# A change to a kernel

A Trainium2 kernel in raw Bass. Each change is traced through the code before it is run; then its result is given, and at the end why.

## The inputs

From the reference program:

~~~python
D_MODEL = 1024
BATCH = 1
SEQ = 1024
DEPTH = 1
GRID_W = 64
CTX_LEN = 256
N_HEADS = 8
N_KV_HEADS = 2
HEAD_DIM = 128
Q_PER_KV = N_HEADS // N_KV_HEADS
ATTN_WIDTH = N_HEADS * HEAD_DIM
KV_WIDTH = N_KV_HEADS * HEAD_DIM
WINDOW = 128
BLOCK = 128
ROPE_THETA = 10000.0
D_RNN = D_MODEL
N_LRU_BLOCKS = 16
LRU_BLOCK = D_RNN // N_LRU_BLOCKS
LRU_C = 8.0
LRU_CONV_W = 4
LRU_CONV_LEFT = 2
N_DIRS = 2
D_FF = 3 * D_MODEL
FFN_CONV_W = 3
N_MOD = 6
EPS = 1e-6
NEG_INF = -1e30
IN_SPLITS = (D_RNN, D_RNN, ATTN_WIDTH, KV_WIDTH, KV_WIDTH, D_MODEL, D_MODEL)
D_IN = sum(IN_SPLITS)
kernel_name = 'hybrid_rglru_swa_convffn_prefix_dit'
_drawn_inputs = setup_inputs
def setup_inputs(seed: int = 0) -> dict:
    key = jax.random.key(seed)
    ks = jax.random.split(key, 32)
    def nrm(k, shape, scale):
        return jax.random.normal(k, shape, jnp.float32) * scale
    u = jax.random.uniform(ks[14], (DEPTH, N_DIRS, D_RNN), jnp.float32, 0.9, 0.999)
    a0 = u ** (1.0 / LRU_C)
    return {
        'x': nrm(ks[0], (BATCH, SEQ, D_MODEL), 1.0),
        'c': nrm(ks[1], (BATCH, D_MODEL), 1.0),
        'ctx': nrm(ks[2], (BATCH, CTX_LEN, D_MODEL), 1.0),
        'c_ctx': nrm(ks[3], (D_MODEL,), 1.0),
        'w_mod': nrm(ks[4], (DEPTH, D_MODEL, N_MOD * D_MODEL), 0.5 * D_MODEL ** -0.5),
        'b_mod': nrm(ks[5], (DEPTH, N_MOD * D_MODEL), 0.02),
        'norm1_w': 1.0 + nrm(ks[6], (DEPTH, D_MODEL), 0.02),
        'w_in': nrm(ks[7], (DEPTH, D_MODEL, D_IN), D_MODEL ** -0.5),
        'lru_conv_w': nrm(ks[8], (DEPTH, LRU_CONV_W, D_RNN), LRU_CONV_W ** -0.5),
        'lru_conv_b': nrm(ks[9], (DEPTH, D_RNN), 0.02),
        'gate_a_w': nrm(ks[10], (DEPTH, N_DIRS, N_LRU_BLOCKS, LRU_BLOCK, LRU_BLOCK), LRU_BLOCK ** -0.5),
        'gate_a_b': nrm(ks[11], (DEPTH, N_DIRS, D_RNN), 0.02),
        'gate_x_w': nrm(ks[12], (DEPTH, N_DIRS, N_LRU_BLOCKS, LRU_BLOCK, LRU_BLOCK), LRU_BLOCK ** -0.5),
        'gate_x_b': nrm(ks[13], (DEPTH, N_DIRS, D_RNN), 0.02),
        'lru_lambda': jnp.log(a0) - jnp.log1p(-a0),
        'sink_logit': nrm(ks[15], (DEPTH, N_HEADS), 0.5),
        'w_o_rnn': nrm(ks[16], (DEPTH, D_RNN, D_MODEL), D_RNN ** -0.5),
        'w_o_attn': nrm(ks[17], (DEPTH, ATTN_WIDTH, D_MODEL), ATTN_WIDTH ** -0.5),
        'w_out': nrm(ks[18], (DEPTH, D_MODEL, D_MODEL), D_MODEL ** -0.5),
        'norm2_w': 1.0 + nrm(ks[19], (DEPTH, D_MODEL), 0.02),
        'w_up': nrm(ks[20], (DEPTH, D_MODEL, 2 * D_FF), D_MODEL ** -0.5),
        'ffn_conv_w': nrm(ks[21], (DEPTH, FFN_CONV_W, 2 * D_FF), FFN_CONV_W ** -0.5),
        'ffn_conv_b': nrm(ks[22], (DEPTH, 2 * D_FF), 0.02),
        'w_down': nrm(ks[23], (DEPTH, D_FF, D_MODEL), D_FF ** -0.5),
        'final_norm_w': 1.0 + nrm(ks[24], (D_MODEL,), 0.02),
    }
def setup_inputs(seed=0):
    import zlib
    import numpy as np
    out = dict(_drawn_inputs(seed))
    spreads = {}
    factors = {'ctx': 2.918,
     'norm1_w': 6.571,
     'gate_a_b': 21.744,
     'gate_x_b': 8.0,
     'sink_logit': 8.0,
     'norm2_w': 8.0,
     'ffn_conv_b': 8.0,
     'final_norm_w': 8.028}
    for name, (base, spread) in spreads.items():
        noise = np.random.default_rng([zlib.crc32(name.encode()), seed]).standard_normal(out[name].shape)
        drawn = base * np.exp(spread * noise) if base else spread * noise
        out[name] = __import__('jax').numpy.asarray(drawn.astype(out[name].dtype))
    for name, factor in factors.items():
        out[name] = (out[name] * factor).astype(out[name].dtype)
    return out
~~~

## The kernel

This version passes the check below. Parts that the changes do not touch are left out, as marked.

~~~python
import numpy as np
import concourse.bass as bass
from concourse import mybir
from contextlib import ExitStack
P = 128
D_MODEL, SEQ, CTX = 1024, 1024, 256
GRID_W, N_HEADS, HEAD_DIM, N_KV = 64, 8, 128, 2
Q_PER_KV = N_HEADS // N_KV
KV_WIDTH = N_KV * HEAD_DIM
D_FF = 3 * D_MODEL
LRU_C, N_MOD = 8.0, 6
EPS, NEG = 1e-6, -1e30
ROPE_THETA = 10000.0
KC = D_MODEL // P
XT = SEQ // P
TT = XT + CTX // P
ALL = CTX + SEQ
HALF = 512
FC = D_FF // P
KQ = KC // 2
# ... lines 21 to 55 left out
    before = np.where(k >= q, 0.0, NEG).astype(np.float32)
    after = np.where(k <= q, 0.0, NEG).astype(np.float32)
    return np.stack([before, after], 1)
def build(nc, D, out):
# ... lines 60 to 62 left out
    mult, add, sub = ALU.mult, ALU.add, ALU.subtract
    SCALE = float(HEAD_DIM) ** -0.5
    CONST = 16512
    RING = CONST + 5888
    HX = RING + 6 * 4096
    B = HX + 65536
    at = {}
    def sb(name, off, shape, dt=f32):
        at[name] = (off, off + (2 if dt == bf16 else 4) * int(np.prod(shape[1:])))
        assert at[name][1] <= 229368, name
        return nc.alloc_sbuf_tensor_at(name, shape, dt, offset=off)
# ... lines 74 to 79 left out
    ident = const("ident", [P, P])
    ones = const("ones", [P, P])
    pcol = const("pcol", [P, N_COL])
    msum = const("msum", [P, 2, 2, KC])
    mod = const("mod", [P, 2, 2, KC])
# ... lines 85 to 87 left out
    lru = const("lru", [P, 8, 2 * KC])
    decay = const("decay", [P, 2, 2 * KC])
    ss = const("ss", [P, TT])
    rms = const("rms", [P, TT])
    rstd0 = const("rstd0", [P, TT])
    sink = const("sink", [P, N_HEADS])
    nsink = const("nsink", [P, N_HEADS])
    epsc = const("epsc", [P, 1])
# ... lines 96 to 106 left out
    hx_hi = sb("hx_hi", HX, [P, KC, SEQ], f32r)
    hx_lo = sb("hx_lo", HX + 32768, [P, KC, SEQ], f32r)
    xraw = sb("xraw", HX + 32768, [P, KC, SEQ])
    xsq = sb("xsq", HX, [P, KC, SEQ])
    wmod_at = [(o, o + 4096) for o in (B, B + 8192, B + 16384, B + 24576, B + 49152, B + 57344, B + 65536, B + 73728)]
    wmod_at[3] = (B + 24576, B + 45056)
    wmod = [[sb(f"wmod{k}_{j}", wmod_at[k][j], [P, D_MODEL]) for j in range(2)] for k in range(KC)]
# ... lines 114 to 117 left out
    silu = [sb(f"silu{e}", B + 81920 + 4096 * e, [P, D_MODEL]) for e in range(2)]
    sgm = [sb(f"sgm{e}", B + 95232 + 4096 * e, [P, D_MODEL]) for e in range(2)]
    rstd_x = sb("rstd_x", B + 90112, [P, SEQ])
    rstd_c = sb("rstd_c", B + 94208, [P, CTX])
# ... lines 122 to 127 stand in the diff
    kout = [sb(f"kout{s}", B + 49152 + 8192 * s, [P, ALL]) for s in range(N_KV)]
    vx = sb("vx", B + 8192, [P, XT, KV_WIDTH])
    vctx = sb("vctx", B + 65536, [P, CTX // P, KV_WIDTH])
# ... lines 131 to 215 left out
    fnrow = sb("fnrow", HX + 32768, [P, D_MODEL])
    osq = sb("osq", HX + 36864, [P, D_MODEL])
    k_d = nc.dram_tensor("k_scratch", [N_KV, P, ALL], f32).ap()
    v_d = nc.dram_tensor("v_scratch", [P, TT, KV_WIDTH], f32).ap()
    in_rest = D["mod_rest"]
# ... lines 221 to 225 left out
    with ctx:
        acc = [ctx.enter_context(nc.psum_tensor(f"acc{s}", [P, SEQ], f32)) for s in range(2)]
        gp = ctx.enter_context(nc.psum_tensor("gp", [P, 4 * HALF], f32))
        names = """c_loaded par_loaded c_sig silu_ready lru_e lru_w consts_set sq_done x_root rstd_done xs_done
        mod_sum mod_add mod_ready hx_m_c hx_hi_c hx_lo_c hx_hi_x hx_lo_x kw_hi_s kw_ready k_full k_read c_sum c_root
        v_full v_read cx_full cx_read rc_full rc_read ctx_loaded late_loaded sq_pair row_loaded row_sig row_silu passed_act
        acc_full k_rope ksv_stored ctx_centre rest_acc rest_ready
# ... lines 233 to 251 stand in the diff
        AT = {name: count for name, (_, count) in LATER.items()}
        x_loaded = [ctx.enter_context(nc.semaphore(f"x_loaded{s}")) for s in range(KC)]
# ... lines 254 to 256 left out
        acc_read = [ctx.enter_context(nc.semaphore(f"acc_read{s}")) for s in range(2)]
# ... lines 258 to 273 left out
        def full(eng, a0, per=0, i=0):
            wait(eng, S["acc_full"], a0 + 1 + per * i)
        def slot_read(eng, a0, per=0, i=0):
            wait(eng, acc_read[a0 % 2], a0 // 2 + 1 + per // 2 * i)
# ... lines 278 to 329 left out
        def pt_bank(j):
            b = j % 3
            return acc[b // 2][:, HALF * (b % 2):HALF * (b % 2 + 1)]
        att_out = acc[1][:, HALF:SEQ]
        stat = [acc[A_ST2 % 2][:, HALF * h:HALF * (h + 1)] for h in range(2)]
        early_columns, late_columns = gp[:, HALF:HALF + 16], [gp[:, HALF * (2 + h):HALF * (2 + h) + 16] for h in range(2)]
        def block_base(n, u):
            if not isinstance(n, int) or 0 < n < XT - 1:
# ... lines 338 to 341 left out
        def _(sp):
            sp.dma_start(silu[0][:, :], D["c"].to_broadcast([P, D_MODEL])).then_inc(S["c_loaded"], 16)
            sp.dma_start(silu[1][:, :], D["c_ctx"].rearrange("(o n) -> o n", o=1).to_broadcast([P, D_MODEL])).then_inc(S["c_loaded"], 16)
            sp.dma_start(pcol[:, :], D["columns"]).then_inc(S["par_loaded"], 16)
# ... lines 346 to 351 stand in the diff
            load_mod(0)
            def load_w(src, n0, kc=KC, per=0, i=0):
# ... lines 354 to 356 left out
            w_in, w_or, w_oa, w_out, w_up = (D[n] for n in ("w_in", "w_o_rnn", "w_o_attn", "w_out", "w_up"))
            w_dn = D["w_down"]
# ... lines 359 to 366 left out
            for k in range(1, KC - 1):
                load_mod(k)
# ... lines 369 to 375 stand in the diff
                load_w(col(w_in, COL_R, n), W_RC + n)
            sp.wait_ge(S["mod_sum"], 2 * KC + 6)
            sp.dma_start(cosA[:, :], D["rope_cos"]).then_inc(S["rope_loaded"], 16)
            sp.dma_start(sinA[:, :], D["rope_sin"]).then_inc(S["rope_loaded"], 16)
            def load_gates(c, waits):
                if waits is not None:
                    wait(sp, S["g_ready"], waits)
                for b in range(2):
                    for q, name in ((0, "gate_a_w"), (2, "gate_x_w")):
                        src = D[name][0].rearrange("d n k m -> k n d m")
# ... lines 386 to 422 left out
            sp.dma_start(cosQ[:, :], D["rope_cos"]).then_inc(S["rope_loaded"], 16)
            sp.dma_start(sinQ[:, :], D["rope_sin"]).then_inc(S["rope_loaded"], 16)
            sp.dma_start(masks[:, :, :], D["masks"]).then_inc(S["late_loaded"], 16)
# ... lines 426 to 503 left out
            def up_step(e, i):
# ... lines 505 to 514 left out
                else:
                    for q in range(2):
                        sp.wait_ge(g_stored[q], GS_AT + 16 * (FC // 2 - 1))
                    for k in range(PK):
                        if k % 2 == 0:
                            sp.wait_ge(S["up_full"], AT["up_full"] + 7 * (NWP - 1) + k // 2 + 1)
# ... lines 521 to 525 left out
            sp.wait_ge(S["up_full"], AT["up_full"] + 7 * NWP)
            for m in range(4):
                sp.dma_start(x1t[m][:, :], x1_d[m]).then_inc(S["x1_loaded"], 16)
            store_row(FC - 1, 0)
            for m in range(4, KC):
                sp.dma_start(x1t[m][:, :], x1_d[m]).then_inc(S["x1_loaded"], 16)
            for q in range(PIECES):
# ... lines 533 to 548 left out
                else:
                    sp.dma_start(fnrow[:, :], D["final_norm_w"].rearrange("(o n) -> o n", o=1).to_broadcast([P, D_MODEL]))\
                        .then_inc(S["fn_loaded"], 16)
# ... lines 552 to 554 left out
            for e in range(2):
                sp.wait_ge(out_stored[e], 16 * XT // 2)
        @block.gpsimd
        def _(pool):
            def ones_of(k):
                return ones[:, :].rearrange("p (o n) -> p o n", o=1).to_broadcast([P, k, P])
            def split_w(n0, kc=KC, last_use=None, per=0, i=0):
                s = n0 % 2
                wait(pool, w_loaded[s], 16 * (n0 // 2 + 1) + 16 * (per // 2) * i)
                if last_use is not None:
                    full(pool, last_use, per, i)
# ... lines 566 to 569 left out
            nc.gpsimd.memset(ones[:, :], 1.0).then_inc(S["consts_set"], 1)
            nc.gpsimd.memset(epsc[:, :], EPS).then_inc(S["consts_set"], 1)
            def low_w(n):
# ... lines 573 to 578 stand in the diff
                pool.wait_ge(S["kw_hi_s"], s + 1)
                nc.gpsimd.tensor_tensor(kw_lo[s][:, :, :], kraw[s][:, :, :], kw_hi[s][:, :, :], sub).then_inc(S["kw_ready"], 1)
            pool.wait_ge(S["mod_sum"], 4 * KC)
# ... lines 582 to 688 left out
            def add_square(m):
                pool.wait_ge(S["sqx_done"], m + 1)
                if m == 0:
                    nc.gpsimd.tensor_scalar(ssum[:, :], sqb[:, :], 1.0, None, mult).then_inc(S["ssx_done"], 1)
                else:
                    pool.wait_ge(S["ssx_done"], m)
                    nc.gpsimd.tensor_tensor(ssum[:, :], ssum[:, :], sqb[:, :], add).then_inc(S["ssx_done"], 1)
# ... lines 696 to 703 left out
        def _(pe):
            mm = nc.tensor.matmul
# ... lines 706 to 713 left out
            def half(a0, n0, h, x_h, x_l, kc=KC, width=HALF, paced=None):
                s = n0 % 2
                o = acc[a0 % 2][:, HALF * h:HALF * h + width]
# ... lines 717 to 724 left out
            def product(a0, n0, x_h, x_l, kc=KC, per=0, i=0, paced=None):
                weights(n0, per, i)
                slot_free(a0, per, i)
# ... lines 728 to 738 stand in the diff
                    if o < 2:
                        pe.wait_ge(S["kw_ready"], o + 1)
# ... lines 741 to 750 left out
            for k in range(KC - 2):
                pe.wait_ge(S["hx_lo_x"], k + 1)
                for o in (2, 3, 0, 1):
                    first_part(k, o)
            for outs in ((2, 3), (0,), (1,)):
                for k in (KC - 2, KC - 1):
                    pe.wait_ge(S["hx_lo_x"], k + 1)
                    for o in outs:
                        first_part(k, o)
            pe.wait_ge(S["k_read"], 1)
            pe.wait_ge(S["sq_done"], KC + 1)
# ... lines 762 to 770 left out
            for j in range(XT // 2):
                if j == 1:
                    pe.wait_ge(S["k_read"], 2)
# ... lines 774 to 777 left out
                last.then_inc(S["v_full"], 1)
            pe.wait_ge(S["hx_lo_c"], 2)
# ... lines 780 to 815 left out
            def first_step():
# ... lines 817 to 823 left out
                part, s = slice(HALF, SEQ), W_S1 % 2
# ... lines 825 to 869 left out
            def branch_part(row, w_h, w_l, k, h):
                part = slice(HALF * h, HALF * (h + 1))
# ... lines 872 to 990 left out
            for ks in (range(KC - 1), range(KC - 1, KC)):
                for h in range(2):
                    part = slice(HALF * h, HALF * (h + 1))
# ... lines 994 to 1044 left out
            def fast_pair(e, i):
                w = 2 * i + e
                begin = isinstance(w, int) and w == 1
                for f, blk in enumerate((B11, T2, T3, T1, B21, T4, B22)):
# ... lines 1049 to 1063 left out
                    last.then_inc(S["up_full"], 1)
# ... lines 1065 to 1102 left out
        def _(act):
            def act_of(o, x, f, **kw):
                return nc.scalar.activation(o, x, f, **kw)
# ... lines 1106 to 1108 left out
            def high_w(n0, sem=None, value=0):
# ... lines 1110 to 1112 left out
                act_of(whi[n0 % 2][:, :, :], wst[n0 % 2][:, :, :], ACT.Copy).then_inc(S["w_hi"], 1)
            row_sigmoid(0)
            row_sigmoid(1)
            act.wait_ge(S["consts_set"], 2)
            act.wait_ge(S["lru_e"], 1)
            act_of(lru[:, 1, :], lru[:, 0, :], ACT.Exp, scale=-1.0).then_inc(S["lru_e"], 1)
# ... lines 1119 to 1135 stand in the diff
            for k in range(KC):
                modulated(k)
                if k == 4:
                    act.wait_ge(S["ctx_loaded"], 16)
                    act_of(csq[:, :, :], craw[:, :, :], ACT.Square).then_inc(S["sq_done"], 1)
            def key_row(kh):
                act.wait_ge(S["k_full"], kh + 1)
# ... lines 1143 to 1146 left out
                act_of(kf[kh][:, :], first_out[kh], ACT.Copy).then_inc(S["k_read"], 1)
            def key_swap(kh):
                act.wait_ge(S["k_read"], kh + 1)
# ... lines 1150 to 1158 left out
            act_of(rstd_c[:, :], gp[:, 0:CTX], ACT.Sqrt, scale=1.0 / D_MODEL, bias=epsc[:, 0:1]).then_inc(S["c_root"], 1)
            def value_rows(j):
                act.wait_ge(S["v_full"], j + 1)
                act.wait_ge(S["mod_sum"], 2 * KC + 4)
                act_of(vx[:, 2 * j:2 * j + 2, :], v_bank(j).rearrange("p (t n) -> p t n", t=2), ACT.Copy).then_inc(S["v_read"], 1)
            for k in range(KC):
# ... lines 1165 to 1172 left out
                if k % KQ == KQ - 1:
                    act.wait_ge(S["hx_m_c"], k + 1)
                    act_of(hc_hi[:, k - KQ + 1:k + 1, :], craw[:, k - KQ + 1:k + 1, :], ACT.Copy).then_inc(S["hx_hi_c"], 1)
# ... lines 1176 to 1184 left out
            act_of(xc[0][:, CTX:], acc[1][:, :], ACT.Identity, scale=lcw(2, 0), bias=colat(pcol, C_LCB, 0)).then_inc(S["xc_centre"], 1)
            act.wait_ge(S["cx_full"], 1)
            act_of(vctx[:, :, :], gp[:, HALF:2 * HALF].rearrange("p (t n) -> p t n", t=2), ACT.Copy).then_inc(S["cx_read"], 1)
# ... lines 1188 to 1194 left out
            for kh in range(N_KV):
                ins = act_of(kout[kh][:, 0:CTX], gp[:, 2 * HALF + CTX * kh:2 * HALF + CTX * (kh + 1)], ACT.Copy)
            ins.then_inc(S["cx_read"], 1)
            def context_centre(c, e):
                act.wait_ge(S["rc_full"], c + 1)
                act_of(xc[e][:, 0:CTX], rc_bank, ACT.Identity, scale=lcw(2, c), bias=colat(pcol, C_LCB, c)).then_inc(S["ctx_centre"], 1)
# ... lines 1201 to 1206 left out
            def centre(c, e):
# ... lines 1208 to 1211 left out
                full(act, A_S1, 2, c)
                act.sem_inc(S["passed_act"], 1)
                act_of(xc[e][:, CTX:], acc[1][:, :], ACT.Identity, scale=lcw(2, c), bias=colat(pcol, C_LCB, c))\
                    .then_inc(S["xc_centre"], 1)
            def gate_sigmoid(c, q):
# ... lines 1217 to 1219 left out
                    act.wait_ge(S["m_done" if is_r else "b_done"], 2 * c - 1 + d)
                dst, base = (sr[d], C_GAB) if is_r else (si[d], C_GXB)
                act_of(dst[:, :], gp[:, 0:ALL], ACT.Sigmoid, bias=colat(pcol, base + KC * d, c)).then_inc(S["gate_read"], 1)
# ... lines 1223 to 1228 stand in the diff
                    act.wait_ge(S["ex_done"], 2 * c + d + 1)
                    act_of(qq[d][:, :], aa[d][:, :], ACT.Square).then_inc(S["sq2_done"], 1)
                    act_of(sr[d][:, :], sr[d][:, :], ACT.Tanh, scale=colat(decay[:, 1, :], KC * d, c)).then_inc(S["th_done"], 1)
            def roots(c):
                for d in range(2):
                    act.wait_ge(S["m_done"], 2 * c + d + 1)
                    act_of(qq[d][:, :], qq[d][:, :], ACT.Sqrt).then_inc(S["root_done"], 1)
            def gelu(c):
                full(act, A_S1 + 1, 2, c)
                dst = Y[:, c, :] if isinstance(c, int) else Y[:, ds(c, 1), :].rearrange("p o n -> p (o n)")
                act_of(dst, acc[0][:, :], ACT.Gelu_apprx_tanh).then_inc(acc_read[0], 1)
# ... lines 1240 to 1271 left out
            def high(dst, src, sem, c):
                act_of(dst[:, c, :], src[:, c, :], ACT.Copy).then_inc(S[sem], 1)
            def high_row(c):
                act_of(r_hi[c][:, :], Y[:, c, :], ACT.Copy).then_inc(S["y_hi_s"], 1)
            def merge_gate(a0, m, s, before):
# ... lines 1277 to 1279 left out
                act_of(sg[s][:, :], acc[1][:, :], ACT.Sigmoid).then_inc(acc_read[1], 1)
# ... lines 1281 to 1435 left out
            for h in range(2):
# ... lines 1437 to 1440 left out
                part = slice(HALF * h, HALF * (h + 1))
# ... lines 1442 to 1446 left out
            for h in range(2):
                for k in range(KC):
                    act.wait_ge(S["n2_a"], KC * h + k + 1)
                    act_of(x_block[(k // KQ, h)][0][:, k % KQ, :], yq[:, k, HALF * h:HALF * (h + 1)], ACT.Identity,
                           bias=rest[:, 1, k:k + 1]).then_inc(S["n2_hi"], 1)
# ... lines 1452 to 1567 left out
            for t in range(XT):
# ... lines 1569 to 1573 left out
                act_of(rms[:, t:t + 1], ss[:, t:t + 1], ACT.Sqrt, scale=1.0 / D_MODEL, bias=epsc[:, 0:1]).then_inc(S["o_rms"], 1)
        @block.vector
        def _(dve):
            v = nc.vector
            links = [0]
            def link(ins):
                links[0] += 1
                ins.then_inc(S["dve_link"], 1)
                dve.wait_ge(S["dve_link"], links[0])
# ... lines 1583 to 1586 left out
                return tile[:, c, c0:c1] if isinstance(c, int) else tile[:, ds(c, 1), c0:c1].rearrange("p o n -> p (o n)")
            dve.wait_ge(S["par_loaded"], 16 * 2)
            lam = pcol[:, C_LAM:C_LAM + 2 * KC]
# ... lines 1590 to 1609 stand in the diff
            def modulation(k, e, between=None):
                n = 2 * KC * e + 2 * k
                if e == 0:
# ... lines 1613 to 1621 left out
                bias = pcol[:, C_BMOD:C_BMOD + 2 * KC].rearrange("p (j k) -> p j k", j=2)
                v.tensor_tensor(mod[:, e, :, k:k + 1], msum[:, e, :, k:k + 1], bias[:, :, k:k + 1], add).then_inc(S["mod_add"], 1)
                dve.wait_ge(S["mod_add"], KC * e + k + 1)
                v.scalar_tensor_tensor(out=mod[:, e, 1, k:k + 1], in0=mod[:, e, 1, k:k + 1], scalar=1.0,
# ... lines 1626 to 1656 stand in the diff
                scaled(k)
            dve.wait_ge(S["silu_ready"], 2)
            modulation(0, 1, between=KC - 1)
            modulation(1, 1)
            for n in range(W_V, W_RC):
                dve.wait_ge(S["w_hi"], n + 1)
                v.tensor_tensor(wlo[n % 2][:, :, :], wst[n % 2][:, :, :], whi[n % 2][:, :, :], sub).then_inc(S["w_ready"], 1)
            for k in range(2, 5):
# ... lines 1665 to 1671 stand in the diff
                part = slice(KQ * half, KQ * (half + 1))
                dve.wait_ge(S["hx_hi_c"], half + 1)
                v.tensor_tensor(hc_lo[:, part, :], craw[:, part, :], hc_hi[:, part, :], sub).then_inc(S["hx_lo_c"], 1)
# ... lines 1675 to 1678 left out
            def taps(dst, src, n, w_at, last_sem, lk):
                for j, sh in ((0, -2), (1, -1), (3, 1)):
                    a, b = max(0, -sh), n - max(0, sh)
                    ins = v.scalar_tensor_tensor(out=dst(a, b), in0=src[:, a + sh:b + sh], scalar=w_at(j),
                                                 in1=dst(a, b), op0=mult, op1=add)
                    if j == 3:
                        ins.then_inc(last_sem, 1)
                    else:
                        lk(ins, j)
            def rotate_key(kh):
                dve.wait_ge(S["k_read"], kh + 1)
# ... lines 1690 to 1693 left out
            def add_swapped_key(kh):
# ... lines 1695 to 1698 left out
                v.tensor_tensor(kx, kx, ks[kh][:, :], add).then_inc(S["k_rope"], 1)
            def in_order(at):
                def then(ins, j):
                    ins.then_inc(S["xc_ready"], 1)
# ... lines 1703 to 1712 left out
            def split_conv(c, e):
# ... lines 1714 to 1716 left out
                dve.wait_ge(S["rc_read"], c + 1)
# ... lines 1718 to 1726 left out
            def recur(c):
                for d in range(2):
# ... lines 1729 to 1732 left out
                    whole = slice(0, ALL) if d == 0 else slice(ALL - 1, None, -1)
                    v.tensor_tensor_scan(aa[d][:, whole], aa[d][:, whole], qq[d][:, whole], 0.0, mult, add)\
                        .then_inc(S["scan_done"], 1)
                dve.wait_ge(S["scan_done"], 2 * c + 2)
                v.tensor_tensor(aa[0][:, CTX:], aa[0][:, CTX:], aa[1][:, 0:SEQ], add).then_inc(S["y_done"], 1)
# ... lines 1738 to 1742 left out
            add_swapped_key(0)
            rotate_key(1)
# ... lines 1745 to 1750 stand in the diff
                context_taps(i, e, 4 * i)
                convolve(i, e, 4 * i + 2)
# ... lines 1753 to 1775 left out
            def gated_branch(m, s, i=0):
# ... lines 1777 to 1784 left out
                v.tensor_tensor(rt[s][:, :], row, ra[s][:, :], mult).then_inc(acc_read[e], 1)
# ... lines 1786 to 1790 left out
            def rotate_queries(i, meanwhile=None):
                for s in range(2):
# ... lines 1793 to 1802 left out
                    v.tensor_tensor(yh, yh, qs[s][:, :], add).then_inc(S["q_rope"], 1)
# ... lines 1804 to 1806 left out
            dve.wait_ge(S["late_loaded"], 32)
# ... lines 1808 to 1820 left out
            def maxima(n, kh, u, h):
# ... lines 1822 to 1830 left out
                if isinstance(n, int) and n == XT - 1:
                    masked(n, kh, h, slice(256, 512), 0, limit, smax[:, kh, h:h + 1]).then_inc(S["s_max"], 1)
                    dve.wait_ge(S["s_max"], 4 * kh + h + 1)
                    masked(n, kh, h, slice(512, 768), 3, smax[:, kh, h:h + 1], low).then_inc(S["s_neg"], 1)
                elif is_edge(n):
                    masked(n, kh, h, slice(256, 768), 1, limit, low).then_inc(S["s_neg"], 1)
                else:
                    masked(n, kh, h, slice(128, 768), 0, limit, low).then_inc(S["s_neg"], 1)
            rotate_queries(KC // 2 - 1, lambda: [maxima(0, 0, 0, h) for h in range(2)])
            def sinks(n, kh, u):
                dve.wait_ge(S["s_neg"], 4 * u + 4)
                if not (isinstance(u, int) and u < 2):
                    dve.wait_ge(S["n_act"], 2 * u - 2)
                    dve.wait_ge(S["n_pool"], u - 1)
                v.tensor_tensor(esink[:, kh, :], negm[:, kh, :], sink[:, Q_PER_KV * kh:Q_PER_KV * (kh + 1)], add)\
                    .then_inc(S["s_es"], 1)
            def denominators(n, kh, u):
                dve.wait_ge(S["s_es"], 2 * u + 2)
                dve.wait_ge(S["s_exp"], 4 * u + 4)
                v.tensor_tensor(rden[:, kh, :], rsum[:, kh, :], esink[:, kh, :], add).then_inc(S["s_rden"], 1)
                dve.wait_ge(S["s_rden"], 2 * u + 1)
                v.reciprocal(rden[:, kh, :], rden[:, kh, :]).then_inc(S["s_rden"], 1)
# ... lines 1853 to 1862 left out
            def attention(n, kh, u, before):
# ... lines 1864 to 1868 left out
                maxima(n, kh, u, 2)
                if before:
# ... lines 1871 to 1880 stand in the diff
                low(y_lo, yq, y_hi, "z_hi_s", "z_lo_s", c)
            def merge(m, s, i=0):
                slot_read(dve, A_S4 + 2 * s, 4, i)
                full(dve, A_S4 + 2 * s + 1, 4, i)
                v.tensor_tensor(sg[s][:, :], acc[0][:, :], sg[s][:, :], mult).then_inc(acc_read[0], 1)
                slot_read(dve, A_S4 + 2 * s + 1, 4, i)
                dve.wait_ge(t1_loaded[s], 16 * i + 16)
                v.tensor_tensor(chunk(yq, m), sg[s][:, :], t1[s][:, :], add).then_inc(S["merged"], 1)
# ... lines 1889 to 1900 left out
            def rest_bias(a0, a1):
                bias = pcol[:, C_BMOD + 2 * KC:C_BMOD + 6 * KC].rearrange("p (a k) -> p a k", a=4)
                v.tensor_tensor(rest[:, a0:a1, :], rest[:, a0:a1, :], bias[:, a0:a1, :], add).then_inc(S["rest_ready"], 1)
# ... lines 1904 to 1932 left out
            for m in range(KC):
# ... lines 1934 to 1945 left out
                for h in range(2 if last else 1):
                    if last and h == 0:
                        dve.wait_ge(S["x1_half"], 1)
                    else:
                        full(dve, A_S5 + m)
                    part = slice(HALF * h, HALF * (h + 1)) if last else slice(0, SEQ)
                    v.scalar_tensor_tensor(out=yq[:, m, part], in0=acc[slot][:, part], scalar=rest[:, 0, m:m + 1],
                                           in1=xres[m % 2][:, part], op0=mult, op1=add)\
                        .then_inc(S["x1_part"] if last and h == 0 else acc_read[slot], 1)
            link(v.tensor_tensor(sh_diff[:, :], rest[:, 1, KQ:], rest[:, 1, 0:KQ], sub))
            def normed(h, k):
                part = slice(HALF * h, HALF * (h + 1))
                v.scalar_tensor_tensor(out=yq[:, k, part], in0=yq[:, k, part], scalar=a2col[:, k:k + 1],
                                       in1=stat[h], op0=mult, op1=mult).then_inc(S["n2_a"], 1)
            def normed_low(h, k):
                part = slice(HALF * h, HALF * (h + 1))
                x_h, x_l = x_block[(k // KQ, h)]
# ... lines 1963 to 1972 stand in the diff
                four = rstd0[:, 4 * h:4 * h + 4]
                dve.wait_ge(S["st_root"], h + 1)
                v.reciprocal(four, rms[:, 4 * h:4 * h + 4]).then_inc(S["st_rstd"], 1)
                dve.wait_ge(S["st_rstd"], AT["st_rstd"] + h + 1)
                v.tensor_tensor(diag[h][:, :, :], ident[:, :].rearrange("p (o n) -> p o n", o=1).to_broadcast([P, XT // 2, P]),
                                four.rearrange("p (t o) -> p t o", o=1).to_broadcast([P, XT // 2, P]), mult)\
                    .then_inc(S["st_diag"], 1)
            for h in range(2):
                if h == 0:
                    dve.wait_ge(S["st_spread"], AT["st_spread"] + 1)
                    full(dve, A_S5 + KC - 1)
                    dve.wait_ge(S["x1_head"], 16 * KC)
                else:
                    full(dve, A_ST2)
# ... lines 1987 to 1992 left out
            dve.wait_ge(S["n2_a"], 2 * KC)
            dve.sem_inc(acc_read[A_ST2 % 2], 1)
# ... lines 1995 to 2001 left out
            for k in range(KQ):
                dve.wait_ge(S["t_sum"], AT["t_sum"] + k + 1)
                v.scalar_tensor_tensor(out=t2f[:, k, :], in0=yq[:, k + KQ, HALF:SEQ], scalar=rest[:, 1, k + KQ:k + KQ + 1],
                                       in1=t1f[:, k, :], op0=add, op1=sub).then_inc(S["t_sum"], 1)
            plain_low(1)
            for k in range(KQ):
                dve.wait_ge(S["t_sum"], AT["t_sum"] + KQ + k + 1)
# ... lines 2009 to 2014 left out
            for k in range(KQ):
                v.scalar_tensor_tensor(out=t3f[:, k, :], in0=yq[:, k + KQ, HALF:SEQ], scalar=sh_diff[:, k:k + 1],
                                       in1=yq[:, k, HALF:SEQ], op0=add, op1=sub).then_inc(S["t_sum"], 1)
            dve.wait_ge(S["t_sum"], AT["t_sum"] + 3 * KQ)
            block_low(T2, t2f[:, :, :], 1)
            block_low(T1, t1f[:, :, :], 2)
            dve.wait_ge(S["t_sum"], AT["t_sum"] + 4 * KQ)
            block_low(T3, t3f[:, :, :], 3)
            def taps_of(p, src):
                dve.wait_ge(S["f_centre"], p + 1)
                v.scalar_tensor_tensor(out=ca[:, 1:SEQ], in0=src[:, 0:SEQ - 1], scalar=conv_col(0, 0, p),
                                       in1=ca[:, 1:SEQ], op0=mult, op1=add).then_inc(S["f_tap"], 1)
                dve.wait_ge(S["f_tap"], AT["f_tap"] + p + 1)
                v.scalar_tensor_tensor(out=ca[:, 0:SEQ - 1], in0=src[:, 1:SEQ], scalar=conv_col(2, 0, p),
                                       in1=ca[:, 0:SEQ - 1], op0=mult, op1=add).then_inc(S["f_conv"], 1)
# ... lines 2030 to 2069 left out
                v.tensor_tensor(ug[:, HALF:SEQ], up_bank[6], uu[:, 1, :], add).then_inc(S["c12_done"], 1)
# ... lines 2071 to 2077 left out
                v.tensor_tensor(uv[:, HALF:SEQ], up_bank[3], uu[:, 0, :], add).then_inc(S["c22_done"], 1)
# ... lines 2079 to 2082 left out
                v.tensor_tensor(ug[:, 0:HALF], up_bank[4], p1[:, :], add).then_inc(S["c11_done"], 1)
# ... lines 2084 to 2086 left out
                v.tensor_tensor(uv[:, 0:HALF], up_bank[5], uu[:, 0, :], add).then_inc(S["c21_done"], 1)
# ... lines 2088 to 2091 left out
                v.tensor_tensor(u2[:, :], up_bank[1], p1[:, :], add).then_inc(S["u2_done"], 1)
# ... lines 2093 to 2167 left out
def columns(a):
    cols = np.zeros((P, N_COL), np.float32)
    for at_col, name in ((C_LAM, "lru_lambda"), (C_N1, "norm1_w"), (C_BMOD, "b_mod"), (C_LCW, "lru_conv_w"), (C_LCB, "lru_conv_b"),
                         (C_GAB, "gate_a_b"), (C_GXB, "gate_x_b"), (C_N2, "norm2_w"), (C_FCB, "ffn_conv_b"), (C_FCW, "ffn_conv_w")):
        part = np.asarray(a[name], np.float32).reshape(-1, P).T
# ... lines 2173 to 2197 left out
    arrays.update(ident=np.eye(P, dtype=np.float32), masks=window_masks(), rope_cos=cos, rope_sin=sin)
# ... lines 2199 to 2203 left out
~~~

## The check

Each version is built for the chip and then run in the instruction-level simulator with its race detector on. The run must end, and the outputs must be finite and agree with the reference within bounds. A version can fail by a data race, a semaphore race, a deadlock, NaN or inf, wrong values, a read of memory that it has not written, or a refusal by the build. The simulator fills memory that was never written with NaN and refuses most reads of bytes that still belong to an earlier tile.

## Change 1, to the kernel above

~~~diff
--- before.py
+++ after.py
@@ -122,6 +122,7 @@
     kraw = [sb(f"kraw{s}", B + 73728 + 4096 * s, [P, KC, P]) for s in range(N_KV)]
     kw_hi = [sb(f"kw_hi{s}", B + 95232 + 4096 * s, [P, KC, P], f32r) for s in range(N_KV)]
     kw_lo = [sb(f"kw_lo{s}", B + 103424 + 4096 * s, [P, KC, P], f32r) for s in range(N_KV)]
+    xdiag = sb("xdiag", HX + 24576, [P, XT, P])
     junk = sb("junk", B + 111616, [P, D_MODEL])
     kf = [sb(f"kf{s}", (B + 90112, B)[s], [P, SEQ]) for s in range(N_KV)]
     ks = [sb(f"ks{s}", (B + 4096, B + 24576)[s], [P, SEQ]) for s in range(N_KV)]
@@ -233,19 +234,19 @@
         w_hi w_ready g_loaded g_zero g_hi_s g_ready xc_centre xc_ready xc_hi xc_lo gate_full
         gate_read ix_done ex_done th_done sq2_done m_done root_done b_done scan_done y_done y_hi_s y_lo_s q_cos q_sin q_rope kv_loaded rope_loaded k_hi_s k_lo_s vc_s s_full s_max s_neg
         s_exp s_es s_rden n_act n_pool n_dve mask_b passed_dve pt_full pt_hi_s pt_lo_s o_full o_read mg_hi mg_lo
-        sqx_done ssx_done st_full st_root x1_half x1_part sq_last n2_a n2_hi n2_lo
+        sqx_done ssx_done sq_columns st_root x1_half x1_part sq_last n2_a n2_hi n2_lo
         z_hi_s z_lo_s merged q_s v_s x1_head x1_last f_centre f_conv f_gelu passed_sp passed_pool dve_link kf_load ga_full ga_read""".split()
         S = {n: ctx.enter_context(nc.semaphore(n)) for n in names}
         LATER = {
             "t_sum": ("xs_done", KC + 1), "t_hi": ("hx_hi_x", KC), "t_lo": ("mod_add", KC + 8), "plain_full": ("rc_full", KC),
             "fac_hi_s": ("sq_done", KC + 1), "fac_ready": ("mod_ready", 2 * KC), "wsum_done": ("mod_sum", 4 * KC),
-            "up_full": ("v_full", 4), "p1_done": ("k_read", 2), "u2_done": ("rc_read", KC), "uu_done": ("rstd_done", 3),
-            "c22_done": ("hx_lo_c", 2), "c21_done": ("hx_lo_x", KC), "c12_done": ("silu_ready", 2), "c11_done": ("lru_w", 1),
+            "up_full": ("v_full", 4), "p1_done": ("k_read", 2), "u2_done": ("rc_read", KC), "uu_done": ("rstd_done", 4),
+            "c22_done": ("hx_lo_c", 2), "c21_done": ("hx_lo_x", KC), "c12_done": ("silu_ready", 2), "c11_done": ("lru_w", 2),
             "f_tap": ("kw_ready", 2), "dn_hi_s": ("c_sig", 2), "dn_ready": ("lru_e", 2), "dn_full": ("k_full", 2),
             "dn_added": ("x_root", 1), "f_hi_s": ("hx_m_c", KC), "f_lo_s": ("ctx_centre", KC), "v_centre": ("c_sum", 1),
             "v_tap": ("hx_hi_c", 2), "v_conv": ("v_read", 4), "f_prod": ("consts_set", 2),
             "o_T": ("cx_full", 2), "o_sq": ("c_root", 1), "o_rms": ("cx_read", 2), "o_done": ("k_rope", 6),
-            "fn_loaded": ("ctx_loaded", 16), "x1_loaded": ("late_loaded", 32), "row_copied": ("kw_hi_s", 2), "st_rstd": ("sq_pair", KC // 2),
+            "fn_loaded": ("ctx_loaded", 16), "x1_loaded": ("late_loaded", 32), "row_copied": ("kw_hi_s", 2), "st_rstd": ("sq_pair", KC - 1), "st_full": ("sq_columns", 1),
             "st_diag": ("vc_s", 2), "st_spread": ("mask_b", 2), "st_sum": ("k_lo_s", 1),
         }
         S.update({name: S[over] for name, (over, _) in LATER.items()})
@@ -346,6 +347,8 @@
             sp.dma_start(sink[:, :], D["sink_logit"].to_broadcast([P, N_HEADS])).then_inc(S["par_loaded"], 16)
             for k in range(KC):
                 sp.dma_start(xraw[:, k, :], D["x_rows"][k]).then_inc(x_loaded[k], 16)
+                if k == KQ:
+                    sp.dma_start(ident[:, :], D["ident"]).then_inc(S["late_loaded"], 16)
             def load_mod(k):
                 for j in range(2):
                     sp.dma_start(wmod[k][j][:, :], D["mod_first"][k, :, j, :]).then_inc(wm_loaded[k], 16)
@@ -369,7 +372,6 @@
             sp.dma_start(craw[:, :, :], D["ctx_rows"]).then_inc(S["ctx_loaded"], 16)
             sp.wait_ge(S["kw_ready"], N_KV)
             load_mod(KC - 1)
-            sp.dma_start(ident[:, :], D["ident"]).then_inc(S["late_loaded"], 16)
             for n in range(2):
                 load_w(col(w_in, COL_V, n), W_V + n)
             for n in range(2):
@@ -573,6 +575,7 @@
                 pool.wait_ge(S["w_hi"], n + 1)
                 nc.gpsimd.tensor_tensor(wlo[n % 2][:, :, :], wst[n % 2][:, :, :], whi[n % 2][:, :, :], sub)\
                     .then_inc(S["w_ready"], 1)
+            pool.wait_ge(S["rstd_done"], 3)
             low_w(0)
             low_w(1)
             for s in range(N_KV):
@@ -728,11 +731,14 @@
                 half(a0, n0, 0, x_h, x_l, kc, paced=paced)
                 half(a0, n0, 1, x_h, x_l, kc).then_inc(S["acc_full"], 1)
             pe.wait_ge(S["consts_set"], 2)
-            for k in range(KC // 2):
-                pe.wait_ge(S["sq_pair"], k + 1)
-                for h in range(2):
-                    last = mm(acc[0][:, HALF * h:HALF * (h + 1)], ones[:, :], xsq[:, 2 * k + 1, HALF * h:HALF * (h + 1)],
-                              start=k == 0, stop=k == KC // 2 - 1)
+            pe.wait_ge(S["sq_pair"], KC - 1)
+            for m in range(XT):
+                last = mm(acc[1][:, 2 * m:2 * m + 2], xsq[:, KC - 1, P * m:P * (m + 1)], ones[:, 0:2], start=True, stop=True)
+            last.then_inc(S["sq_columns"], 1)
+            for h in range(2):
+                pe.wait_ge(S["rstd_done"], h + 2)
+                last = mm(acc[0][:, HALF * h:HALF * (h + 1)], ones[:, :],
+                          xdiag[:, 4 * h:4 * h + 4, :].rearrange("p t n -> p (t n)"), start=True, stop=True)
             last.then_inc(S["acc_full"], 1)
             def first_part(k, o):
                 if k == 0:
@@ -1119,17 +1125,17 @@
             for k in range(KC):
                 act.wait_ge(x_loaded[k], 16)
                 act_of(xsq[:, k, :], xraw[:, k, :], ACT.Square).then_inc(S["sq_done"], 1)
-            full(act, 0)
-            for h in range(2):
-                part = slice(HALF * h, HALF * (h + 1))
-                ins = act_of(rstd_x[:, part], acc[0][:, part], ACT.Sqrt, scale=1.0 / D_MODEL, bias=epsc[:, 0:1])
-                ins.then_inc(S["x_root"] if h == 0 else acc_read[0], 1)
+            act_of(rms[:, 8:9], epsc[:, 0:1], ACT.Sqrt)
             high_w(0)
             high_w(1)
+            act.wait_ge(S["sq_columns"], 1)
+            act_of(rms[:, 0:XT], acc[1][:, 0:2 * XT:2], ACT.Sqrt, scale=1.0 / D_MODEL, bias=epsc[:, 0:1]).then_inc(S["x_root"], 1)
             for s in range(N_KV):
                 act.wait_ge(kw_loaded[s], 16)
                 act.wait_ge(S["silu_ready"], 2)
                 act_of(kw_hi[s][:, :, :], kraw[s][:, :, :], ACT.Copy).then_inc(S["kw_hi_s"], 1)
+            full(act, 0)
+            act_of(rstd_x[:, :], acc[0][:, :], ACT.Copy).then_inc(acc_read[0], 1)
             def modulated(k):
                 act.wait_ge(S["xs_done"], k + 1)
                 act_of(hx_hi[:, k, :], xraw[:, k, :], ACT.Identity, bias=mod[:, 0, 0, k:k + 1]).then_inc(S["hx_hi_x"], 1)
@@ -1223,6 +1229,8 @@
             def decays(c):
                 if not (isinstance(c, int) and c == 0):
                     act.wait_ge(S["y_done"], 2 * c)
+                else:
+                    act.wait_ge(S["lru_w"], 2)
                 for d in range(2):
                     act.wait_ge(S["gate_read"], 4 * c + 1 + d)
                     act_of(aa[d][:, :], sr[d][:, :], ACT.Exp, scale=colat(decay[:, 0, :], KC * d, c)).then_inc(S["ex_done"], 1)
@@ -1590,20 +1598,6 @@
             link(v.tensor_scalar(lru[:, 7, :], lam, -1.0, None, mult))
             v.tensor_tensor(lru[:, 0, :], lam, lru[:, 7, :], ALU.max).then_inc(S["lru_e"], 1)
             v.tensor_scalar(nsink[:, :], sink[:, :], -1.0, None, mult).then_inc(S["lru_w"], 1)
-            dve.wait_ge(S["lru_e"], 2)
-            link(v.tensor_scalar(lru[:, 2, :], lru[:, 1, :], 2.0, None, add))
-            link(v.reciprocal(lru[:, 3, :], lru[:, 2, :]))
-            link(v.tensor_tensor(lru[:, 2, :], lru[:, 1, :], lru[:, 3, :], mult))
-            link(v.tensor_tensor(lru[:, 3, :], lru[:, 2, :], lru[:, 2, :], mult))
-            link(v.tensor_scalar(lru[:, 4, :], lru[:, 3, :], 1.0 / 19, None, mult))
-            for o in (17, 15, 13, 11, 9, 7, 5, 3):
-                link(v.scalar_tensor_tensor(out=lru[:, 4, :], in0=lru[:, 4, :], scalar=1.0 / o, in1=lru[:, 3, :],
-                                            op0=add, op1=mult))
-            link(v.scalar_tensor_tensor(out=lru[:, 5, :], in0=lru[:, 4, :], scalar=1.0, in1=lru[:, 2, :], op0=add, op1=mult))
-            link(v.tensor_scalar(lru[:, 6, :], lru[:, 7, :], 0.0, None, ALU.max))
-            link(v.scalar_tensor_tensor(out=lru[:, 4, :], in0=lru[:, 5, :], scalar=2.0, in1=lru[:, 6, :], op0=mult, op1=add))
-            link(v.tensor_scalar(decay[:, 0, :], lru[:, 4, :], -LRU_C, None, mult))
-            link(v.tensor_scalar(decay[:, 1, :], lru[:, 4, :], LRU_C, None, mult))
             def silu_row(e):
                 dve.wait_ge(S["c_sig"], e + 1)
                 v.tensor_tensor(silu[e][:, :], silu[e][:, :], sgm[e][:, :], mult).then_inc(S["silu_ready"], 1)
@@ -1626,31 +1620,34 @@
                                        in1=pcol[:, C_N1 + k:C_N1 + k + 1], op0=add, op1=mult).then_inc(S["mod_ready"], 1)
             def scaled(k):
                 dve.wait_ge(S["mod_ready"], k + 1)
-                v.scalar_tensor_tensor(out=xraw[:, k, :], in0=xraw[:, k, :], scalar=mod[:, 0, 1, k:k + 1], in1=rstd_x[:, :],
+                if k == 0:
+                    full(dve, 0)
+                else:
+                    dve.wait_ge(acc_read[0], 1)
+                v.scalar_tensor_tensor(out=xraw[:, k, :], in0=xraw[:, k, :], scalar=mod[:, 0, 1, k:k + 1],
+                                       in1=rstd_x[:, :] if k else acc[0][:, :],
                                        op0=mult, op1=mult).then_inc(S["xs_done"], 1)
             def low_x(k):
                 dve.wait_ge(S["hx_hi_x"], k + 1)
                 v.scalar_tensor_tensor(out=hx_lo[:, k, :], in0=xraw[:, k, :], scalar=mod[:, 0, 0, k:k + 1], in1=hx_hi[:, k, :],
                                        op0=add, op1=sub).then_inc(S["hx_lo_x"], 1)
-            def pair_squares(j):
-                dve.wait_ge(S["sq_done"], 2 * j + 2)
-                v.tensor_tensor(xsq[:, 2 * j + 1, :], xsq[:, 2 * j + 1, :], xsq[:, 2 * j, :], add).then_inc(S["sq_pair"], 1)
             silu_row(0)
-            pair_squares(0)
-            pair_squares(1)
             silu_row(1)
-            pair_squares(2)
-            pair_squares(3)
+            for k in range(1, KC):
+                dve.wait_ge(S["sq_done"], k + 1)
+                if k > 1:
+                    dve.wait_ge(S["sq_pair"], k - 1)
+                v.tensor_tensor(xsq[:, k, :], xsq[:, k, :], xsq[:, k - 1, :], add).then_inc(S["sq_pair"], 1)
             dve.wait_ge(S["silu_ready"], 1)
             modulation(0, 0)
+            dve.wait_ge(S["x_root"], 1)
+            v.reciprocal(rstd0[:, 0:XT], rms[:, 0:XT]).then_inc(S["rstd_done"], 1)
+            dve.wait_ge(S["rstd_done"], 1)
+            dve.wait_ge(S["late_loaded"], 16)
             for h in range(2):
-                if h == 0:
-                    dve.wait_ge(S["x_root"], 1)
-                else:
-                    dve.wait_ge(acc_read[0], 1)
-                part = slice(HALF * h, HALF * (h + 1))
-                v.reciprocal(rstd_x[:, part], rstd_x[:, part]).then_inc(S["rstd_done"], 1)
-            dve.wait_ge(S["rstd_done"], 2)
+                v.tensor_tensor(xdiag[:, 4 * h:4 * h + 4, :], ident[:, :].rearrange("p (o n) -> p o n", o=1).to_broadcast([P, 4, P]),
+                                rstd0[:, 4 * h:4 * h + 4].rearrange("p (t o) -> p t o", o=1).to_broadcast([P, 4, P]), mult)\
+                    .then_inc(S["rstd_done"], 1)
             scaled(0)
             for k in range(1, KC):
                 modulation(k, 0, between=k - 1)
@@ -1665,7 +1662,7 @@
                 modulation(k, 1)
             dve.wait_ge(S["c_root"], 1)
             v.reciprocal(rstd_c[:, :], rstd_c[:, :]).then_inc(S["rstd_done"], 1)
-            dve.wait_ge(S["rstd_done"], 3)
+            dve.wait_ge(S["rstd_done"], 4)
             v.tensor_tensor(craw[:, :, :], craw[:, :, :], rstd_c[:, :].rearrange("p (o n) -> p o n", o=1).to_broadcast([P, KC, CTX]),
                             mult).then_inc(S["xs_done"], 1)
             def low_context(half):
@@ -1745,6 +1742,20 @@
             context_taps(0, 0, 2)
             split_conv(0, 0)
             add_swapped_key(1)
+            dve.wait_ge(S["lru_e"], 2)
+            link(v.tensor_scalar(lru[:, 2, :], lru[:, 1, :], 2.0, None, add))
+            link(v.reciprocal(lru[:, 3, :], lru[:, 2, :]))
+            link(v.tensor_tensor(lru[:, 2, :], lru[:, 1, :], lru[:, 3, :], mult))
+            link(v.tensor_tensor(lru[:, 3, :], lru[:, 2, :], lru[:, 2, :], mult))
+            link(v.tensor_scalar(lru[:, 4, :], lru[:, 3, :], 1.0 / 19, None, mult))
+            for o in (17, 15, 13, 11, 9, 7, 5, 3):
+                link(v.scalar_tensor_tensor(out=lru[:, 4, :], in0=lru[:, 4, :], scalar=1.0 / o, in1=lru[:, 3, :],
+                                            op0=add, op1=mult))
+            link(v.scalar_tensor_tensor(out=lru[:, 5, :], in0=lru[:, 4, :], scalar=1.0, in1=lru[:, 2, :], op0=add, op1=mult))
+            link(v.tensor_scalar(lru[:, 6, :], lru[:, 7, :], 0.0, None, ALU.max))
+            link(v.scalar_tensor_tensor(out=lru[:, 4, :], in0=lru[:, 5, :], scalar=2.0, in1=lru[:, 6, :], op0=mult, op1=add))
+            link(v.tensor_scalar(decay[:, 0, :], lru[:, 4, :], -LRU_C, None, mult))
+            v.tensor_scalar(decay[:, 1, :], lru[:, 4, :], LRU_C, None, mult).then_inc(S["lru_w"], 1)
             def chunk_step(i, e, j):
                 if later(i, 2):
                     recur(i - 2)
@@ -1871,10 +1882,10 @@
                     low_block(*before, 1)
                     low_block(*before, 2)
                 maxima(n, kh, u, 3)
-                sinks(n, kh, u)
                 if before:
                     low_block(*before, 3)
                     low_block(*before, 4)
+                sinks(n, kh, u)
                 denominators(n, kh, u)
             units(dve, attention, lambda n, kh, u: [low_block(n, kh, u, j) for j in range(NKB)])
             for c in range(KC):
@@ -1963,10 +1974,10 @@
                 dve.wait_ge(S["n2_hi"], KC * h + k + 1)
                 v.scalar_tensor_tensor(out=x_l[:, k % KQ, :], in0=yq[:, k, part], scalar=rest[:, 1, k:k + 1],
                                        in1=x_h[:, k % KQ, :], op0=add, op1=sub).then_inc(S["n2_lo"], 1)
-            dve.wait_ge(S["st_full"], 1)
+            dve.wait_ge(S["st_full"], AT["st_full"] + 1)
             v.tensor_copy(rstd0[:, 0:8], early_columns[:, 0:16:2]).then_inc(S["st_sum"], 1)
             for h in range(2):
-                dve.wait_ge(S["st_full"], h + 2)
+                dve.wait_ge(S["st_full"], AT["st_full"] + h + 2)
                 dve.wait_ge(S["st_sum"], AT["st_sum"] + h + 1)
                 v.tensor_tensor(rms[:, 4 * h:4 * h + 4], late_columns[h][:, 8 * h:8 * h + 8:2], rstd0[:, 4 * h:4 * h + 4], add)                    .then_inc(S["st_sum"], 1)
             for h in range(2):
~~~

### Trace

1. The diff, hunk by hunk.
 - `xdiag`: 4096 bytes at HX+24576.
 - Semaphores: `sq_columns` is new and `st_full` becomes an alias of it. Offsets change for `uu_done` (4), `c11_done` (2) and `st_rstd` (KC-1).
 - SP: the `ident` load moves up, after x row 4.
 - Pool: a wait on `rstd_done` 3 before `low_w(0)`.
 - PE: ones-products over `xsq` become eight column products into acc[1] and two spreads into acc[0].
 - ACT: a dummy Sqrt into rms[:,8:9], a root from acc[1], and a Copy of acc[0] to `rstd_x`.
 - ACT `decays(0)`: a wait on `lru_w` 2.
 - DVE: the lru chain moves after `add_swapped_key(1)`; squares are chained; the reciprocal goes to `rstd0`; `xdiag` is built; `scaled(0)` reads acc[0].
 - DVE attention: `sinks` moves behind two `low_block` calls.
 - DVE statistics: `st_full` waits gain an offset.

2. Does `xdiag` overwrite live squares? `xsq` row 6 covers HX+24576 to HX+28672, exactly `xdiag`. Its last reader is the DVE add at k=7, which brings `sq_pair` to 7. PE waits on 7, increments `sq_columns`, ACT then increments `x_root`, and DVE waits on that before building. The later writer is `modulated(6)` into `hx_hi`, on ACT after `full(act, 0)`, which follows PE's reads. The overlay closes.

3. Is the arithmetic right? The chain k=1..7 adds row k-1 into row k, waiting on `sq_pair` k-1 from k=2, so row 7 holds the sum of all eight. For m=0..7, `xsq[:, 7, 128m:128m+128]` is stationary and `ones[:, 0:2]` moving, giving [128, 2] in columns 2m and 2m+1. Each has `start=True`; the Trainium skill's PSUM page says that clears bits and not data, and no product accumulates, so earlier columns survive. ACT reads `0:16:2`, eight values, into rms[:,0:8]. The spread sums ident[p,n]·rstd0[p,t] over p, giving rstd of position 128t+n at column 128t+n, 512 columns per half. Values and shapes agree.

4. Do the counts agree?
 - `sq_pair`: 7 increments, and `st_rstd` starts at KC-1 = 7.
 - `rstd_done`: one reciprocal, two `xdiag` halves, one context reciprocal = 4. The context wait is 4 and `uu_done` is 4.
 - `lru_w`: `nsink` then the last decay = 2, matching `c11_done`.
 - `x_root` stays 1, so `dn_added` holds. `acc_read[0]` still gets one early increment.
 - `st_full` begins at 1; the printed waits add AT. Any other waits on it are left out.

5. Can the wait on `late_loaded` 16 be met by the masks load? The masks DMA is issued after `sp.wait_ge(S["mod_sum"], 2 * KC + 6)`, a value reached by later modulations issued behind this DVE wait. Only `ident` can supply the first 16. `ident` is a constant tile of its own, so loading it early displaces nothing.

6. Does the new Pool wait close a cycle? Pool needs `rstd_done` 3, which needs ACT's root, which now follows `high_w(0)` and `high_w(1)`. Directly behind SP's wait on `kw_ready` comes `load_mod(KC - 1)`, then the reloads for W_V, which the DVE loop over `range(W_V, W_RC)` handles separately from 0 and 1. The first two loads are in left-out lines; nothing printed puts Pool before them. `kw_hi` waits on `silu_ready` 2, issued by DVE ahead of the squares. No cycle is shown.

7. Is `decay` ready? ACT's `decays(0)` waits on `lru_w` 2. DVE's chain needs only `lru_e` 2, one increment from DVE and one from ACT, both early. Intermediate steps use `link`. The final increment completes after `decay[:, 1]`, and `decay[:, 0]` was linked before it.

8. Who reads acc[0] now? ACT:
 `full(act, 0)` then `act_of(rstd_x[:, :], acc[0][:, :], ACT.Copy).then_inc(acc_read[0], 1)`.
 DVE, in `scaled(0)`: `full(dve, 0)`, then `in1=rstd_x[:, :] if k else acc[0][:, :]`.
 Both waits are for `acc_full` 1, given once by PE after the second half. Both accesses span all 128 partitions and columns 0..1023, two whole banks. Does another wait order them? DVE's other wait is `mod_ready` 1, from its own `modulation(0, 0)`. ACT's preceding work is `kw_hi`, which waits on `kw_loaded` and `silu_ready`, both independent of `scaled(0)`. For k=1..7 DVE waits on `acc_read[0]` 1, so those trips follow the Copy; trip 0 does not. If `kw_hi` is finished when PE completes, both engines start on the same increment.

9. Is a pair of reads harmless? They change no bytes, so ordinary memory ordering is not broken. The Trainium skill's PSUM page says two engines on one bank and quadrant at once raise `PSUM_COLLISION`, a ScalarE read with a VectorE read included, and colliding readers mostly get wrong data. The neighbouring code orders such pairs: `rotate_key` waits on `k_read`. The pair in step 8 is therefore an unordered bank conflict.

10. Is acc[1] safe? ACT's root read precedes `x_root`, then `rstd_done`, `xs_done` and `hx_lo_x`; `first_part` waits on that last one before writing. Later writers of acc[0] also wait on `hx_lo_x`, behind DVE's read.

11. Does moving `sinks` hang? `low_block(*before, 3)` and 4 now come before `s_es`. A cycle would need ACT to wait on `s_es` before producing those blocks; the ACT attention order is left out, so nothing is concluded.

12. Weighing: overlays, counts and arithmetic close. The one fault in printed lines is the unordered ACT and DVE read of acc[0], a PSUM bank conflict met early in the run. It depends on the check treating two reads as a conflict. The moved `sinks` is a lesser, unseen risk. The forecast is a data race of the bank-conflict kind.

Verdict before the run: it fails with a data race (chance of passing: 42 in 100).

### Result

The version failed with a data race.

~~~text
PsumBankConflict: PSUM bank conflict (core 0): Activation READ(acc0) and the earlier DVE READ(acc0) both use PSUM bank 0, partitions 0-31, and nothing orders them: the earlier instruction is DVE instruction #20 and engine Activation is only synchronized with DVE instructions through #19.
Prior Instruction I-9018 : DVE TensorScalarPtr wait:S[acc_full]>=1 out=[dt.float32@xraw_77_set:[[8192, 128], [1, 1024]]] in=[dt.float32@xraw_77_set:[[8192, 128], [1, 1024]], dt.float32@mod_53_set+8:[[32, 128], [1, 1]], dt.float32@acc0_set:[[1024, 128], [1, 1024]]] op0=AluOpType.mult reverse0=False op1=AluOpType.mult reverse1=False apply_transpose=False is_tensor_scalar_addr=False is_scalar_tensor_tensor=True is_tensor_tensor_scan=False negate_second_output=False  update:S[xs_done]++1
Current Instruction I-7251 : ACT Activation wait:S[acc_full]>=1 out=[dt.float32@rstd_x_103_set:[[1024, 128], [1, 1024]]] in=[dt.float32@acc0_set:[[1024, 128], [1, 1024]], 0, 1, 0] func=ActivationFunctionType.Copy  update:S[acc_read0]++1
~~~

## Trying a fix

Step 8 found it. I-9018, the DVE's #20, is `scaled(0)`; I-7251 is the `rstd_x` Copy. Both read `acc0` bank 0 on `acc_full` 1, and ACT is ordered only through #19. The Copy must wait for `xs_done` 1, which keeps the direct PSUM read.

~~~diff
--- before.py
+++ after.py
@@ -1136,4 +1136,5 @@
                 act_of(kw_hi[s][:, :, :], kraw[s][:, :, :], ACT.Copy).then_inc(S["kw_hi_s"], 1)
             full(act, 0)
+            act.wait_ge(S["xs_done"], 1)
             act_of(rstd_x[:, :], acc[0][:, :], ACT.Copy).then_inc(acc_read[0], 1)
             def modulated(k):
~~~

`scaled(0)` needs `mod_ready` 1 and `acc_full` 1, neither given by the Copy, so the wait closes no cycle. The second `xs_done` increment waits for `acc_read[0]`, hence follows the Copy, and no count changes. `acc_read[0]` now also covers the DVE's read. The run stopped early, so the remaining risks are left-out `st_full` waits without the new offset, and the moved `sinks` and lru chain. A pass is more likely than not. Chance of passing: 72 in 100.

The patched version passed the check.

The run confirms that waiting for `xs_done` 1 orders the Copy behind `scaled(0)` and closes no cycle in the simulator; the patched version was not run on a chip. This cures the fault and keeps the direct PSUM read. The whole Copy now follows the whole direct read, over both banks of `acc[0]`. Making `scaled(0)` wait for `acc_read[0]` instead would also order the pair, but would put the Copy ahead of the direct read.

## Why change 1 failed

The rule is in the message and in the Trainium skill's PSUM page: two engines may not use one bank and 32-partition quadrant at once, reads against reads included. Before the change ACT alone read acc[0] here, and DVE took `rstd_x` from SBUF behind `x_root` and `acc_read[0]`. A chip can be harmed, by wrong data as well as by the error; whether the two reads overlap in time there was not run.

The trace in hindsight. The forecast of the trace was right. Step 8 decided it by finding both reads behind one `acc_full` value, and step 9 supplied the rule for two reads.

Step 9 has one remark that the printed lines do not support. It offers "`rotate_key` waits on `k_read`" as ordering "such pairs", but the printed Copy that increments `k_read` shows no competing DVE read of that bank, and the lines between are left out.

Steps 4, 6 and 11 left doubts over lines that are not printed: other waits on `st_full`, the first weight loads and ACT's attention order. The patched version keeps the `st_full` alias, the early `ident` load, the Pool wait and the moved `sinks`, so its pass settles those doubts for the simulator.

To carry over. When a change lets a second engine read a PSUM bank directly in a 32-partition quadrant that another engine also reads, check that one reader waits, directly or through other waits, for the other reader to finish; a shared wait on the producer leaves the two reads unordered, and the PSUM page counts reads against reads as a collision.
